# A change to a kernel

A Trainium2 kernel in Tile for eight cores. Each change is traced through the code before it is run; then its result is given, and at the end why.

## The inputs

From the reference program:

~~~python
D_MODEL = 2048
BATCH = 1
SEQ = 256
DEPTH = 2
CHUNK = 64
N_EVEN = (DEPTH + 1) // 2
N_ODD = DEPTH // 2
D_A = D_MODEL // 2
A_HEADS = 8
A_HEAD_DIM = D_A // A_HEADS
CONV_W = 4
LRU_C = 8.0
D_B = D_MODEL // 2
B_GROUPS = 8
B_GROUP_DIM = D_B // B_GROUPS
B_BLOCK = 128
C_HEADS = 8
C_HEAD_DIM = (D_MODEL // 2) // C_HEADS
D_C = C_HEADS * C_HEAD_DIM
SB_QBLOCK = 128
D_D = D_MODEL // 2
POOL_WINDOWS = (2, 4, 8, 16)
D_GROUPS = len(POOL_WINDOWS)
D_GROUP_DIM = D_D // D_GROUPS
D_FF = -(-8 * D_MODEL // (3 * 256)) * 256
ALPHA = (2 * DEPTH) ** 0.25
BETA = (8 * DEPTH) ** -0.25
EPS = 1e-5
kernel_name = "hybrid_rglru_gmlp_stickbreak_pool_deepnorm"
_first_inputs = setup_float32
_narrow_inputs = setup_float32
~~~

The reference program's inputs, by name, type and shape, before any split over the cores:

~~~text
x: bfloat16 [1, 256, 2048]
c: bfloat16 [1, 2048]
ada_w: bfloat16 [2, 2048, 12288]
ada_b: bfloat16 [2, 12288]
norm_g: bfloat16 [2, 2, 2048]
norm_b: bfloat16 [2, 2, 2048]
ffn_w_gate: bfloat16 [2, 2048, 5632]
ffn_w_up: bfloat16 [2, 2048, 5632]
ffn_w_down: bfloat16 [2, 5632, 2048]
ab_w_in: bfloat16 [1, 2048, 4096]
ab_conv_w: bfloat16 [1, 4, 1024]
ab_conv_b: bfloat16 [1, 1024]
ab_w_r: bfloat16 [1, 8, 128, 128]
ab_b_r: bfloat16 [1, 8, 128]
ab_w_i: bfloat16 [1, 8, 128, 128]
ab_b_i: bfloat16 [1, 8, 128]
ab_lambda: bfloat16 [1, 1024]
ab_vnorm_g: bfloat16 [1, 1024]
ab_vnorm_b: bfloat16 [1, 1024]
ab_w_s: bfloat16 [1, 8, 128, 128]
ab_b_s: bfloat16 [1, 8, 128]
ab_w_out: bfloat16 [1, 2048, 2048]
cd_w_in: bfloat16 [1, 2048, 4096]
cd_w_pool: bfloat16 [1, 4, 256, 256]
cd_pool_scale: bfloat16 [1, 1024]
cd_w_out: bfloat16 [1, 2048, 2048]
~~~

## The kernel

This version passes the check below. Parts that the changes do not touch are left out, as marked.

~~~python
from concourse import mybir
import concourse.bass as bass
from concourse.masks import make_identity
BF = mybir.dt.bfloat16
F32 = mybir.dt.float32
ACT = mybir.ActivationFunctionType
OP = mybir.AluOpType
AX = mybir.AxisListType
ALL = ("core_a", "core_b", "hbm")
G8 = [list(range(8))]
ALPHA = 4 ** 0.25
EPS = 1e-5
def input_shard_spec():
    return {
# ... lines 15 to 19 left out
        "cd_w_out": (None, None, ALL),
        "ab_w_r": (None, ALL, None, None),
        "ab_w_i": (None, ALL, None, None),
        "ab_b_r": (None, ALL, None),
        "ab_b_i": (None, ALL, None),
        "ab_lambda": (None, ALL),
        "ab_conv_w": (None, None, ALL),
        "ab_conv_b": (None, ALL),
        "ab_vnorm_g": (None, ALL),
        "ab_vnorm_b": (None, ALL),
        "ab_w_s": (None, ALL, None, None),
        "ab_b_s": (None, ALL, None),
        "norm_g": (None, None, ALL),
        "norm_b": (None, None, ALL),
# ... lines 34 to 40 stand in the diff
    with (
        tc.sbuf_pool(name="const", bufs=1) as cp,
        tc.sbuf_pool(name="wts", bufs=1) as wp,
        tc.sbuf_pool(name="acts", bufs=1) as ap,
        tc.sbuf_pool(name="scr", bufs=2) as sp,
        tc.psum_pool(name="mm", bufs=6) as pm,
        tc.psum_pool(name="aux", bufs=2) as pa,
        tc.manual_schedule(engines={mybir.EngineType.SP, mybir.EngineType.PE, mybir.EngineType.DVE, mybir.EngineType.Activation}),
    ):
        body(tc, nc, pid, ins, outs[0], cp, wp, ap, sp, pm, pa)
def body(tc, nc, pid, ins, out, cp, wp, ap, sp, pm, pa):
    V, S, T, P, SY = nc.vector, nc.scalar, nc.tensor, nc.gpsimd, nc.sync
    def mm():
        return pm.tile([128, 512], F32, name="mm")
    def aux(dt=F32):
        return pa.tile([128, 512 if dt == F32 else 1024], dt, name="aux", tag="aux")
    hist = []
    small = []
    def load(dst, src):
        i = SY.dma_start(out=dst, in_=src)
# ... lines 61 to 67 stand in the diff
                mybir.DependencyInfo(mybir.DependencyClass.Sync, mybir.DependencyReason.DATA),
                reason="keep few loads in flight")
        hist.append(i)
    def load_ada(l, t):
        v = ins["ada_w"][l].rearrange("(p k) (t n) -> p k t n", p=128, t=6)
        ts = []
        for h in range(2):
            t_ = wp.tile([128, 8, 256], BF, name="ada", bufs=6)
            for j in range(2):
                load(t_[:, 4 * j:4 * j + 4, :], v[:, 8 * h + 4 * j:8 * h + 4 * j + 4, t, bass.ds(pid * 256, 256)])
            ts.append(t_)
        return ts
    def load_wout(name):
        v = ins[name][0].rearrange("(k p) n -> p k n", p=128)
        ts = []
        for h in range(4):
            t_ = wp.tile([128, 4, 256], BF, name="wout", bufs=4)
            load(t_[:], v[:, 4 * h:4 * h + 4, :])
            ts.append(t_)
        return ts
    def load_gu(l):
        res = []
        for a, (c0, n) in enumerate(((0, 384), (384, 320))):
            res.append([[], []])
            for c in range(4):
                for h, nm in enumerate(("ffn_w_gate", "ffn_w_up")):
                    t_ = wp.tile([128, 4, n], BF, name=f"gu{a}", bufs=8)
                    load(t_[:], ins[nm][l].rearrange("(k p) n -> p k n", p=128)[:, 4 * c:4 * c + 4, c0:c0 + n])
                    res[-1][h].append(t_)
        return res
    wd5 = wp.tile([128, 2048], BF, name="wd5")
    def load_wd(l):
        ws = []
        for k in range(6):
            n = 128 if k < 5 else 64
            t_ = wp.tile([128, 2048], BF, name="wd", bufs=5) if k < 5 else wd5
            for h in range(2):
                load(t_[0:n, h * 1024:(h + 1) * 1024], ins["ffn_w_down"][l][k * 128:k * 128 + n, h * 1024:(h + 1) * 1024])
            ws.append(t_)
        return ws
# ... lines 108 to 110 left out
    S.dma_start(out=cc16[:], in_=ins["c"][0].rearrange("(p k) -> p k", p=128))
    xo = cp.tile([128, 2, 256], BF, name="xo")
    S.dma_start(out=xo[:], in_=ins["x"][0].rearrange("(t p) d -> p t d", p=128)[:, :, bass.ds(pid * 256, 256)])
    lamc = cp.tile([128, 1], BF, name="lamc")
    S.dma_start(out=lamc[:], in_=ins["ab_lambda"].rearrange("a p -> p a"))
    rowsa = cp.tile([128, 128], BF, name="rowsa")
    V.memset(rowsa[:], 0.0)
    rows = cp.tile([128, 128], BF, name="rows")
    V.memset(rows[:], 0.0)
    adab = ins["ada_b"].rearrange("l (t r) -> (l t) r", t=6)
    for j in range(2):
        S.dma_start(out=rowsa[12 * j:12 * j + 12, :], in_=adab[:, bass.ds(pid * 256 + j * 128, 128)])
    wri = cp.tile([128, 2, 128], BF, name="wri")
    wsr = cp.tile([128, 128], BF, name="wsr")
    small.extend((
        (rows[R_VG:R_VG + 1, :], ins["ab_vnorm_g"][:, :]),
        (rows[R_VB:R_VB + 1, :], ins["ab_vnorm_b"][:, :]),
        (rows[R_BS:R_BS + 1, :], ins["ab_b_s"][0]),
        (rows[R_NG:R_NG + 8, :], ins["norm_g"].rearrange("a b (j n) -> (a b j) n", j=2)),
        (rows[R_NB:R_NB + 8, :], ins["norm_b"].rearrange("a b (j n) -> (a b j) n", j=2)),
        (rows[R_PS:R_PS + 8, :], ins["cd_pool_scale"].rearrange("a (e n) -> (a e) n", e=8)),
        (rows[R_CW:R_CW + 4, :], ins["ab_conv_w"][0]),
        (rows[R_BR:R_BR + 1, :], ins["ab_b_r"][0]),
        (rows[R_BI:R_BI + 1, :], ins["ab_b_i"][0]),
        (rows[R_CB:R_CB + 1, :], ins["ab_conv_b"][:, :]),
        (wri[:, 0, :], ins["ab_w_r"][0, 0]),
        (wri[:, 1, :], ins["ab_w_i"][0, 0]),
        (wsr[:], ins["ab_w_s"][0, 0]),
    ))
    ada_t = {}
    for t in range(2):
        ada_t[0, t] = load_ada(0, t)
    QORD = (3, 0, 1, 2)
    v = ins["ab_w_in"][0].rearrange("(k p) n -> p k n", p=128)
    win0 = wp.tile([128, 2, 4096], BF, name="win")
    for q in QORD:
        for h in range(2):
            c0 = q * 1024 + h * 512
            load(win0[:, :, c0:c0 + 512], v[:, :, c0:c0 + 512])
    ada_t[0, 2] = load_ada(0, 2)
# ... lines 151 to 161 stand in the diff
    S.activation(out=th[:], in_=cc16[:], func=ACT.Tanh, scale=0.5)
    V.tensor_scalar(out=th[:], in0=th[:], scalar1=0.5, scalar2=0.5, op0=OP.mult, op1=OP.add)
    csil = cp.tile([128, 16], BF, name="csil")
    V.tensor_tensor(out=csil[:], in0=th[:], in1=cc16[:], op=OP.mult)
    la = cp.tile([128, 1], F32, name="la")
    S.activation(out=la[:], in_=lamc[:], func=ACT.Softplus, scale=-1.0)
    onf = cp.tile([128, 128], F32, name="onf")
    V.memset(onf[:], 1.0)
    warm = cp.tile([128, 1], F32, name="warm")
    S.activation(out=warm[:], in_=onf[:, 0:1], func=ACT.Gelu_apprx_tanh)
    onb = cp.tile([128, 1], BF, name="onb")
    V.memset(onb[:], 1.0)
    nhalf = cp.tile([128, 2], F32, name="nhalf")
    V.memset(nhalf[:], -0.5)
    px = aux(BF)
    for j in range(2):
        for t in range(2):
            T.transpose(px[:, j * 256 + t * 128: j * 256 + t * 128 + 128], xo[:, t, j * 128:(j + 1) * 128], idb[:])
    ax = ap.tile([128, 2, 256], F32, name="ax", bufs=1)
    V.tensor_scalar(out=ax[:].rearrange("p a b -> p (a b)"), in0=px[:, 0:512], scalar1=ALPHA, scalar2=None, op0=OP.mult)
    adav = cp.tile([128, 2, 6, 2], F32, name="adav")
    def ada(l, t):
        aw = ada_t[l, t]
        pz = aux()
        r0 = 6 * l + t
        T.matmul(pz[:, 0:2], lhsT=rowsa[:], rhs=idb[:, r0:r0 + 13:12], start=True, stop=True)
        for k in range(16):
            for j in range(2):
                T.matmul(pz[:, j:j + 1], lhsT=aw[k // 8][:, k % 8, j * 128:(j + 1) * 128], rhs=csil[:, k:k + 1],
                         start=False, stop=True, skip_group_check=True)
        V.tensor_copy(out=adav[:, l, t, :], in_=pz[:, 0:2])
    def ng(l, s):
        return con["vecs"][:, R_NG + 4 * l + 2 * s:R_NG + 4 * l + 2 * s + 2]
    def nb(l, s):
        return con["vecs"][:, R_NB + 4 * l + 2 * s:R_NB + 4 * l + 2 * s + 2]
    def make_G(l, s):
        la_, t0 = (l, 3) if s == 0 else (l + 1, 0)
        gv = cp.tile([128, 3, 2], F32, name=f"gv{l}{s}")
        V.scalar_tensor_tensor(out=gv[:, 0, :], in0=adav[:, la_, t0 + 1, :], scalar=1.0, in1=ng(l, s), op0=OP.add, op1=OP.mult)
        V.scalar_tensor_tensor(out=gv[:, 1, :], in0=adav[:, la_, t0 + 1, :], scalar=1.0, in1=nb(l, s), op0=OP.add, op1=OP.mult)
        V.tensor_tensor(out=gv[:, 1, :], in0=gv[:, 1, :], in1=adav[:, la_, t0, :], op=OP.add)
        V.tensor_scalar(out=gv[:, 2, :], in0=gv[:, 0, :], scalar1=-1.0, scalar2=None, op0=OP.mult)
        return gv
    def gate1p(l, t):
        g = cp.tile([128, 2], F32, name=f"g1p{l}{t}")
        V.tensor_scalar(out=g[:], in0=adav[:, l, t, :], scalar1=1.0, scalar2=None, op0=OP.add)
        return g
    con = {}
    def consts1():
        pv = aux(BF)
        T.transpose(pv[:, 0:128], rows[:], idb[:])
        vecs = cp.tile([128, 128], F32, name="vecs")
        V.tensor_copy(out=vecs[:], in_=pv[:, 0:128])
        pbc = aux()
        for i, r in enumerate((R_VG, R_VB, R_BS)):
            T.matmul(pbc[:, i * 128:(i + 1) * 128], lhsT=idb[:, r:r + 1].broadcast_to([128, 128]), rhs=rows[:], start=True, stop=True)
        vgb = cp.tile([128, 2, 128], BF, name="vgb")
        V.tensor_copy(out=vgb[:].rearrange("p a b -> p (a b)"), in_=pbc[:, 0:256])
        bsb = cp.tile([128, 128], F32, name="bsb")
        V.tensor_copy(out=bsb[:], in_=pbc[:, 256:384])
        pw = aux(BF)
        T.transpose(pw[:, 0:128], wsr[:], idb[:])
        wst = cp.tile([128, 128], BF, name="wst")
        V.tensor_copy(out=wst[:], in_=pw[:, 0:128])
        V.memset(wst[64:128, 0:64], 0.0)
        con.update(vecs=vecs, vgb=vgb, bsb=bsb, wst=wst)
    def consts2():
        vecs = con["vecs"]
        Kp = cp.tile([128, 2], F32, name="Kp")
        V.tensor_scalar(out=Kp[:, 0:1], in0=la[:], scalar1=4.0, scalar2=None, op0=OP.mult)
        V.tensor_scalar(out=Kp[:, 1:2], in0=la[:], scalar1=-4.0, scalar2=None, op0=OP.mult)
        hb = cp.tile([128, 2], F32, name="hb")
        V.tensor_scalar(out=hb[:], in0=vecs[:, R_BR:R_BR + 2], scalar1=0.5, scalar2=None, op0=OP.mult)
        cdg = cp.tile([128, 4, 128], BF, name="cdg")
        for j in range(4):
            V.tensor_scalar(out=cdg[:, j, :], in0=idb[:], scalar1=vecs[:, R_CW + j:R_CW + j + 1], scalar2=None, op0=OP.mult)
        ngb = cp.tile([128, 2, 8], F32, name="ngb")
        V.tensor_scalar(out=ngb[:, 0, :], in0=vecs[:, R_NG:R_NG + 8], scalar1=ALPHA, scalar2=None, op0=OP.mult)
        V.tensor_scalar(out=ngb[:, 1, :], in0=vecs[:, R_NB:R_NB + 8], scalar1=ALPHA, scalar2=None, op0=OP.mult)
        con.update(Kp=Kp, hb=hb, cdg=cdg, ngb=ngb)
    ada(0, 0)
    ada(0, 1)
    sc1 = cp.tile([128, 2], F32, name="sc1")
    V.tensor_scalar(out=sc1[:], in0=adav[:, 0, 1, :], scalar1=1.0, scalar2=None, op0=OP.add)
    hT = ap.tile([128, 2, 256], BF, name="hT", tag="mb", bufs=1)
# ... lines 247 to 253 stand in the diff
    for b in (0, 2):
# ... lines 255 to 261 stand in the diff
    P.memset(act5[64:128, :], 0.0)
    P.memset(wd5[64:128, :], 0.0)
    def stats_finish(rcv, n):
        tot = sp.tile([128, 4], F32, name="tot")
        V.tensor_reduce(out=tot[:], in_=rcv[:].rearrange("p r s -> p s r"), axis=AX.X, op=OP.add)
        mrs = sp.tile([128, 6], F32, name="mrs")
        V.tensor_scalar(out=mrs[:, 0:4], in0=tot[:], scalar1=1.0 / n, scalar2=None, op0=OP.mult)
        m2 = sp.tile([128, 2], F32, name="m2")
        V.tensor_tensor(out=m2[:], in0=mrs[:, 0:2], in1=mrs[:, 0:2], op=OP.mult)
        V.tensor_tensor(out=m2[:], in0=mrs[:, 2:4], in1=m2[:], op=OP.subtract)
        V.tensor_scalar(out=m2[:], in0=m2[:], scalar1=0.0, scalar2=EPS, op0=OP.max, op1=OP.add)
        P.tensor_tensor(out=mrs[:, 4:6], in0=m2[:], in1=nhalf[:], op=OP.pow)
        return mrs
    def residual_bufs():
# ... lines 276 to 282 stand in the diff
        for j in range(2):
            V.tensor_copy(out=snd[:, j, 256:257], in_=gv[:, 2, j:j + 1])
            V.tensor_copy(out=snd[:, j, 257:258], in_=gv[:, 1, j:j + 1])
        for j in range(2):
            V.scalar_tensor_tensor(out=r[:, j, :], in0=prs(j), scalar=g1p[:, j:j + 1], in1=ax[:, j, :], op0=OP.mult, op1=OP.add)
# ... lines 288 to 293 stand in the diff
        st = ap.tile([128, 4], F32, name="st", bufs=2)
        pst = aux()
        for j in range(2):
            V.tensor_copy(out=rb[:, 0, j, :], in_=r[:, j, :])
            S.activation(out=rb[:, 1, j, :], in_=r[:, j, :], func=ACT.Square)
        for q in range(2):
            for t in range(2):
                for j in range(2):
                    T.matmul(pst[:, 2 * q + t:2 * q + t + 1], lhsT=rb[:, q, j, t * 128:(t + 1) * 128], rhs=onb[:, 0:1],
                             start=j == 0, stop=j == 1)
        V.tensor_copy(out=st[:], in_=pst[:, 0:4])
        i_ = cc.remote_dma_broadcast_einops(ste[:], st[:], remote_sem=sem, repeat="R p f -> S p R f")
        cc.wait_inc(sem, i_, acquire=[ste[:]])
    def stats_bcast(ste):
        mrs = stats_finish(ste, 2048)
        dg = sp.tile([128, 4, 128], F32, name="dg", bufs=1)
        for q, c in enumerate((0, 1, 4, 5)):
            V.tensor_scalar(out=dg[:, q, :], in0=idf[:], scalar1=mrs[:, c:c + 1], scalar2=None, op0=OP.mult)
        pb = aux()
        T.matmul(pb[:], lhsT=onf[:], rhs=dg[:].rearrange("p a b -> p (a b)"), start=True, stop=True)
        mb = ap.tile([128, 2, 256], F32, name="mb", tag="mb", bufs=1)
        V.tensor_copy(out=mb[:, 0, :], in_=pb[:, 0:256])
        S.activation(out=mb[:, 1, :], in_=pb[:, 256:512], func=ACT.Copy)
        return mb
    def next_ax(r, mb, l, s):
        ax = ap.tile([128, 2, 256], F32, name="ax", bufs=1)
        V.tensor_tensor(out=ax[:], in0=r[:], in1=mb[:, 0:1, :].broadcast_to([128, 2, 256]), op=OP.subtract)
        V.tensor_tensor(out=ax[:], in0=ax[:], in1=mb[:, 1:2, :].broadcast_to([128, 2, 256]), op=OP.mult)
        for j in range(2):
            c = 4 * l + 2 * s + j
            V.tensor_scalar(out=ax[:, j, :], in0=ax[:, j, :], scalar1=ngb[:, 0, c:c + 1], scalar2=ngb[:, 1, c:c + 1],
                            op0=OP.mult, op1=OP.add)
        return ax
    def ln_tile(ps, mb, a=0, b=128, shift=0):
        z1 = sp.tile([128, 256], F32, name="z1", bufs=2)
        V.scalar_tensor_tensor(out=z1[a:b, :], in0=mb[a:b, 0, :], scalar=ps[a:b, 256:257], in1=ps[a:b, 0:256], op0=OP.mult, op1=OP.add)
        z2 = sp.tile([128, 256], F32, name="z2", bufs=2)
        V.tensor_tensor(out=z2[a - shift:b - shift, :], in0=z1[a:b, :], in1=mb[a:b, 1, :], op=OP.mult)
        return z2
    def half_k(pt, w, rcv, j):
        for R in range(8):
            T.matmul(pt[:, 0:258], lhsT=w(2 * R + j), rhs=rcv[:, j, R, :], start=(j == 0 and R == 0), stop=(j == 1 and R == 7))
    def ffn_hidden(rcv, ste, gu):
        act = ap.tile([128, 5, 256], BF, name="act", bufs=1)
        gl = ap.tile([128, 16, 128], BF, name="gl", tag="gl", bufs=1)
        def wsl(h, m):
            return lambda k: gu[m // 3][h][k // 4][:, k % 4, (m % 3) * 128:(m % 3) * 128 + 128]
        def epilogue(m, pg, pu, mb):
            bc = sp.tile([128, 2], F32, name="bc", bufs=3)
            S.activation(out=bc[:, 0:1], in_=pg[:, 257:258], func=ACT.Copy)
            S.activation(out=bc[:, 1:2], in_=pu[:, 257:258], func=ACT.Copy)
            zg = ln_tile(pg, mb)
            sg = sp.tile([128, 256], F32, name="sg", bufs=1)
            S.activation(out=sg[:], in_=zg[:], func=ACT.Silu, bias=bc[:, 0:1])
            zu = ln_tile(pu, mb)
            V.scalar_tensor_tensor(out=act[:, m, :], in0=zu[:], scalar=bc[:, 1:2], in1=sg[:], op0=OP.add, op1=OP.mult)
        first = [mm() for _ in range(6)]
        for c in range(4):
            for i in range(6):
                w = wsl(i % 2, i // 2)
                for k in range(4 * c, 4 * c + 4):
                    T.matmul(first[i][:, 0:258], lhsT=w(k), rhs=rcv[:, k % 2, k // 2, :], start=k == 0, stop=k == 15)
            if c == 1:
                mb = stats_bcast(ste)
        for m in range(3):
            epilogue(m, first[2 * m], first[2 * m + 1], mb)
        for c in range(4):
            for h in range(2):
                V.tensor_copy(out=gl[:, 4 * c:4 * c + 4, h * 64:(h + 1) * 64], in_=gu[1][h][c][:, :, 256:320])
        for m in range(3, 5):
            pts = [mm(), mm()]
            for h in range(2):
                for j in range(2):
                    half_k(pts[h], wsl(h, m), rcv, j)
            epilogue(m, pts[0], pts[1], mb)
        pt = mm()
        for j in range(2):
            half_k(pt, lambda k: gl[:, k, :], rcv, j)
        bc = sp.tile([128, 2], F32, name="bc", bufs=3)
        S.activation(out=bc[0:64, 0:1], in_=pt[0:64, 257:258], func=ACT.Copy)
        S.activation(out=bc[0:64, 1:2], in_=pt[64:128, 257:258], func=ACT.Copy)
        zg = ln_tile(pt, mb, 0, 64)
        sg = sp.tile([128, 256], F32, name="sg", bufs=1)
        S.activation(out=sg[0:64, :], in_=zg[0:64, :], func=ACT.Silu, bias=bc[0:64, 0:1])
        zu = ln_tile(pt, mb, 64, 128, 64)
        V.scalar_tensor_tensor(out=act5[0:64, :], in0=zu[0:64, :], scalar=bc[0:64, 1:2], in1=sg[0:64, :], op0=OP.add, op1=OP.mult)
        return act, mb
    def ffn_bufs():
# ... lines 382 to 388 stand in the diff
                         start=k == 0, stop=k == 5)
        def evac(pd, j, s_):
            if s_ % 2 == 0:
                V.tensor_copy(out=snd2[:, j, s_, :], in_=pd[:, 0:256])
            else:
                S.activation(out=snd2[:, j, s_, :], in_=pd[:, 0:256], func=ACT.Copy)
        for j in range(2):
            s0 = 0
            if j == 0:
                s0 = 5
                pds = [mm() for _ in range(s0)]
                for s_ in range(s0):
                    part(pds[s_], 2 * s_, range(5))
                for s_ in range(s0):
                    part(pds[s_], 2 * s_, (5,))
                    evac(pds[s_], 0, s_)
            for s_ in range(s0, 8):
                pd = mm()
                part(pd, 2 * s_ + j, range(6))
# ... lines 408 to 414 stand in the diff
                T.matmul(pr[:, 0:256], lhsT=idb[:], rhs=rc2[:, j, R, :], start=R == 0, stop=R == 7)
            return pr[:, 0:256]
        return prs
    def out_proj(yev, qs, wks):
        pts = [mm(), mm()]
        for i, q in enumerate(qs):
            for j in range(2):
                for R in range(8):
                    T.matmul(pts[j][:, 0:256], lhsT=wks(q, R, j), rhs=yev[q][:, R, :], start=i == 0 and R == 0, stop=i == 1 and R == 7)
        return lambda j: pts[j][:, 0:256]
    def zin(i):
        return zr[i // 2][:, i % 2]
# ... lines 427 to 433 stand in the diff
                ps = mm()
                for h in range(2):
# ... lines 436 to 452 stand in the diff
            for R in range(8):
                T.matmul(pvb[:, t * 128:(t + 1) * 128], lhsT=zin(0)[:, R, t * 128:(t + 1) * 128], rhs=idb[:], start=R == 0, stop=R == 7)
        vg = ap.tile([128, 2, 128], F32, name="vg")
        vst = ap.tile([128, 4], F32, name="vst")
        for t in range(2):
            S.activation(out=vg[:, t, :], in_=pvb[:, t * 128:(t + 1) * 128], func=ACT.Gelu_apprx_tanh, accum_out=vst[:, t:t + 1])
        for t in range(2):
# ... lines 460 to 467 stand in the diff
        xap = ap.tile([128, 260], BF, name="xap", tag="mg")
        V.memset(xap[:, 0:4], 0.0)
        V.tensor_copy(out=xap[:, 4:260], in_=pxa[:, 0:256])
        pcv = aux()
        for j in range(4):
            T.matmul(pcv[:, 0:256], lhsT=cdg[:, j, :], rhs=xap[:, 1 + j:257 + j], start=j == 0, stop=j == 3)
        xc = ap.tile([128, 256], BF, name="xc")
        V.tensor_scalar(out=xc[:], in0=pcv[:, 0:256], scalar1=vecs[:, R_CB:R_CB + 1], scalar2=None, op0=OP.add)
        pri = aux()
        for q in range(2):
            T.matmul(pri[:, q * 256:(q + 1) * 256], lhsT=wri[:, q, :], rhs=xc[:], start=True, stop=True)
        tri = ap.tile([128, 2, 256], F32, name="tri", tag="ma")
        for q in range(2):
            S.activation(out=tri[:, q, :], in_=pri[:, q * 256:(q + 1) * 256], func=ACT.Tanh, scale=0.5, bias=hb[:, q:q + 1])
        av = sp.tile([128, 256], F32, name="av", bufs=1)
        S.activation(out=av[:], in_=tri[:, 0, :], func=ACT.Exp, scale=Kp[:, 1:2], bias=Kp[:, 1:2])
        Tt = ap.tile([128, 256], F32, name="Tt", tag="mc")
        S.activation(out=Tt[:], in_=tri[:, 0, :], func=ACT.Tanh, scale=Kp[:, 0:1], bias=Kp[:, 0:1])
        qd = sp.tile([128, 256], F32, name="qd", bufs=1)
        V.tensor_tensor(out=qd[:], in0=av[:], in1=av[:], op=OP.mult)
        V.scalar_tensor_tensor(out=qd[:], in0=qd[:], scalar=1.0, in1=Tt[:], op0=OP.add, op1=OP.mult)
        S.activation(out=qd[:], in_=qd[:], func=ACT.Sqrt, scale=0.25)
        ix = sp.tile([128, 256], F32, name="ix", bufs=1)
        V.scalar_tensor_tensor(out=ix[:], in0=tri[:, 1, :], scalar=1.0, in1=xc[:], op0=OP.add, op1=OP.mult)
        pga, pub = mm(), mm()
        for i, pt in ((2, pga), (3, pub)):
            for R in range(8):
                T.matmul(pt[:, 0:256], lhsT=idb[:], rhs=zin(i)[:, R, :], start=R == 0, stop=R == 7)
        gga = ap.tile([128, 256], F32, name="gga", tag="md")
        S.activation(out=gga[:], in_=pga[:, 0:256], func=ACT.Gelu_apprx_tanh)
        gub = ap.tile([128, 256], F32, name="gub", tag="me")
        S.activation(out=gub[:], in_=pub[:, 0:256], func=ACT.Gelu_apprx_tanh)
        mrs = stats_finish(vse, 1024)
        vn = ap.tile([128, 2, 128], BF, name="vn")
        for t in range(2):
            V.tensor_scalar(out=vn[:, t, :], in0=vg[:, t, :], scalar1=mrs[:, t:t + 1], scalar2=mrs[:, 4 + t:5 + t],
                            op0=OP.subtract, op1=OP.mult)
        V.tensor_tensor(out=vn[:], in0=vn[:], in1=vgb[:, 0:1, :].broadcast_to([128, 2, 128]), op=OP.mult)
        V.tensor_tensor(out=vn[:], in0=vn[:], in1=vgb[:, 1:2, :].broadcast_to([128, 2, 128]), op=OP.add)
        psv = aux()
        for t in range(2):
            T.matmul(psv[:, t * 128:(t + 1) * 128], lhsT=vn[:, t, :], rhs=wst[:], start=True, stop=True)
        V.tensor_tensor(out=ix[:], in0=ix[:], in1=qd[:], op=OP.mult)
        hs = sp.tile([128, 256], F32, name="hs", bufs=1)
        V.tensor_tensor_scan(out=hs[:], data0=av[:], data1=ix[:], initial=0.0, op0=OP.mult, op1=OP.add)
        V.tensor_tensor(out=ycol[:, 0, :], in0=hs[:], in1=gga[:], op=OP.mult)
        sv = sp.tile([128, 2, 128], F32, name="sv", tag="qd", bufs=1)
        V.tensor_tensor(out=sv[:], in0=psv[:, 0:256].rearrange("p (a b) -> p a b", a=2),
# ... lines 516 to 531 stand in the diff
    wsel = cp.tile([128, 1], F32, name="wsel")
    V.tensor_copy(out=wsel[:], in_=wtab[:, bass.ds(pid, 1)])
    tms = sp.tile([128, 256], F32, name="tms", tag="z1", bufs=2)
    P.iota(tms[:], pattern=[[1, 256]], base=0, channel_multiplier=-1, allow_small_or_imprecise_dtypes=True)
    icn = sp.tile([128, 256], F32, name="icn", tag="z2", bufs=2)
    P.iota(icn[:], pattern=[[1, 256]], base=1, channel_multiplier=0, allow_small_or_imprecise_dtypes=True)
    V.tensor_scalar(out=icn[:], in0=icn[:], scalar1=wsel[:, 0:1], scalar2=None, op0=OP.min)
    V.reciprocal(out=icn[:], in_=icn[:])
    bge = sp.tile([128, 256], F32, name="bge", tag="z2", bufs=2)
    V.tensor_scalar(out=bge[:], in0=tms[:], scalar1=0.0, scalar2=None, op0=OP.is_ge)
    V.scalar_tensor_tensor(out=bge[:], in0=tms[:], scalar=wsel[:, 0:1], in1=bge[:], op0=OP.is_lt, op1=OP.mult)
    band = cp.tile([128, 384], BF, name="band")
    bnf = sp.tile([128, 256], F32, name="bnf", tag="z1", bufs=2)
    V.tensor_tensor(out=bnf[:], in0=bge[:], in1=icn[:], op=OP.mult)
    V.tensor_tensor(out=band[:, 0:128], in0=bnf[:, 0:128], in1=idf[:], op=OP.subtract)
# ... lines 547 to 560 stand in the diff
    def between0():
        res["ax"] = next_ax(r, mb, 0, 0)
        for l, t in ((0, 5), (1, 0), (1, 1)):
# ... lines 564 to 573 stand in the diff
    wd1 = load_wd(1)
    ada_t[1, 5] = load_ada(1, 5)
    def zw(q):
        return lambda k: win1[:, k, q * 128:(q + 1) * 128]
    rcv0, ste0 = rcv, ste
    ycol = ap.tile([128, 2, 256], BF, name="ycol", bufs=2)
    yev = ap.tile([128, 2, 8, 256], BF, name="yev", tag="ev8", bufs=4)
    rcv, ste = residual_bufs()
    with tc.collective(replica_groups=G8, shared_outs=[yev[:], rcv[:], ste[:]], sems=5) as cc:
# ... lines 583 to 634 stand in the diff
        T.matmul(ppl[:, 128:256], lhsT=pvt[:, 0, 1, :], rhs=band[:, 256:384], start=False, stop=True)
# ... lines 636 to 642 stand in the diff
        T.matmul(pav[:, 128:256], lhsT=pvt[:, 1, 1, :], rhs=wT[:, 256:384], start=False, stop=True)
# ... lines 644 to 657 stand in the diff
        r = residual_norm(cc, cc.sems[2:5], prs, ax, g1p, gv10, rcv, ste)
    snd2, rc2 = ffn_bufs()
    act, mb = ffn_hidden(rcv, ste, gu1)
    res = {}
# ... lines 662 to 681 stand in the diff
            po = mm()
            for j in range(2):
                T.transpose(po[:, j * 128:j * 128 + 128], r[:, j, t * 128:(t + 1) * 128], idf[:])
            sq = sp.tile([128, 256], F32, name="sq", tag="z1", bufs=2)
            S.activation(out=sq[:], in_=po[:, 0:256], func=ACT.Square, accum_out=st[:, 2 + t:3 + t])
            V.tensor_reduce(out=st[:, t:t + 1], in_=po[:, 0:256], axis=AX.X, op=OP.add)
            res[t] = po
        i_ = cc.remote_dma_broadcast_einops(ste[:], st[:], remote_sem=cc.sems[2], repeat="R p f -> S p R f")
        cc.wait_inc(cc.sems[2], i_, acquire=[ste[:]])
        for t in range(2):
            V.tensor_tensor(out=rg[:, t, :], in0=res[t][:, 0:256], in1=gb[:, 0, :], op=OP.mult)
        mrs = stats_finish(ste, 2048)
        nm = sp.tile([128, 2], F32, name="nm")
        V.scalar_tensor_tensor(out=nm[:], in0=mrs[:, 0:2], scalar=-1.0, in1=mrs[:, 4:6], op0=OP.mult, op1=OP.mult)
        ot = ap.tile([128, 2, 256], BF, name="ot", tag="me")
        for t in range(2):
            z1 = sp.tile([128, 256], F32, name="z1", bufs=2)
            V.scalar_tensor_tensor(out=z1[:], in0=gb[:, 0, :], scalar=nm[:, t:t + 1], in1=gb[:, 1, :], op0=OP.mult, op1=OP.add)
            V.scalar_tensor_tensor(out=ot[:, t, :], in0=rg[:, t, :], scalar=mrs[:, 4 + t:5 + t], in1=z1[:], op0=OP.mult, op1=OP.add)
            i_ = cc.remote_dma_broadcast_einops(oev[:, t], ot[:, t], remote_sem=cc.sems[3 + t], repeat="R p f -> S p R f")
            cc.wait_inc(cc.sems[3 + t], i_, acquire=[oev[:, t]])
        for t in range(2):
            SY.dma_start(out=out[0, t * 128:(t + 1) * 128, :].rearrange("p (r n) -> p r n", r=8), in_=oev[:, t])
~~~

## The check

Each version is built for the chip and then run in the instruction-level simulator with its race detector on. The run must end, and the outputs must be finite and agree with the reference within bounds. A version can fail by a data race, a semaphore race, a deadlock, NaN or inf, wrong values, a read of memory that it has not written, or a refusal by the build. The simulator fills memory that was never written with NaN and refuses most reads of bytes that still belong to an earlier tile. Tile gives a tile its slot at its first write; tiles of one tag take their slots in the order in which the code first writes them, while other ready work may be reordered; a deadlock over slots is found when the kernel is built.

## Change 1, to the kernel above

~~~diff
--- before.py
+++ after.py
@@ -34,7 +34,6 @@
     }
 R_VG, R_VB, R_BS = 0, 32, 64
 R_ADA, R_NG, R_NB, R_PS, R_CW, R_BR, R_BI, R_LAM, R_CB = 1, 33, 41, 65, 73, 77, 78, 79, 80
-MEMKEEP = 4
 def kernel(tc, ins, outs):
     nc = tc.nc
     pid = nc.partition_id()
@@ -61,7 +60,10 @@
         if len(hist) > 2 and small:
             SY.dma_start(out=small[0][0], in_=small[0][1])
             small.pop(0)
-        keep = MEMKEEP if len(hist) > 20 else 8
+        n = 1
+        for d in dst.shape:
+            n *= d
+        keep = 8 if len(hist) <= 20 else 3 if n > 170000 else 4
         if len(hist) >= keep:
             tc.add_manual_dep(
                 i.ins, hist[-keep].ins.name,
@@ -151,11 +153,8 @@
     wout = load_wout("ab_w_out")
     ada_t[0, 3] = load_ada(0, 3)
     ada_t[0, 4] = load_ada(0, 4)
+    zs = [wp.tile([128, 8, 256], BF, name="zs", tag="wd", bufs=5) for _ in range(4)]
     gu0 = load_gu(0)
-    wd0 = load_wd(0)
-    ada_t[0, 5] = load_ada(0, 5)
-    ada_t[1, 0] = load_ada(1, 0)
-    ada_t[1, 1] = load_ada(1, 1)
     idb = cp.tile([128, 128], BF, name="idb")
     V.tensor_copy(out=idb[:], in_=idf[:])
     th = sp.tile([128, 16], F32, name="thc", bufs=1)
@@ -247,7 +246,6 @@
     for j in range(2):
         V.tensor_scalar(out=hT[:, j, :], in0=px[:, j * 256:(j + 1) * 256], scalar1=sc1[:, j:j + 1],
                         scalar2=adav[:, 0, 0, j:j + 1], op0=OP.mult, op1=OP.add)
-    zs = [ap.tile([128, 2, 8, 256], BF, name="zs", tag="ev8", bufs=4) for _ in range(2)]
     zr = [ap.tile([128, 2, 8, 256], BF, name="zr", tag="ev8", bufs=4) for _ in range(2)]
     mneg = cp.tile([128, 3, 128], BF, name="mneg")
     P.memset(mneg[:], 0.0)
@@ -255,7 +253,7 @@
         P.affine_select(out=mneg[:, b, :], in_=mneg[:, b, :], pattern=[[1, 128]], compare_op=OP.is_gt, fill=-1e30,
                         base=0, channel_multiplier=-1)
     nu = cp.tile([128, 2, 128], F32, name="nu")
-    P.memset(nu[:], -1.0)
+    P.memset(nu[:], -(128.0 ** 0.5))
     P.affine_select(out=nu[:, 0, :], in_=nu[:, 0, :], pattern=[[-1, 128]], compare_op=OP.is_ge, fill=0.0,
                     base=0, channel_multiplier=1)
     act5 = cp.tile([128, 256], BF, name="act5")
@@ -276,7 +274,7 @@
         rcv = ap.tile([128, 2, 8, 258], BF, name="rcv", tag="ev8", bufs=4)
         ste = ap.tile([128, 8, 4], F32, name="ste", bufs=2)
         return rcv, ste
-    def residual_norm(cc, sems, prs, ax, g1p, gv, rcv, ste):
+    def residual_norm(cc, sems, prs, ax, g1p, gv, rcv, ste, between=lambda: None):
         r = ap.tile([128, 2, 256], F32, name="r", bufs=1)
         snd = ap.tile([128, 2, 258], BF, name="snd", bufs=2)
         rb = ap.tile([128, 2, 2, 256], BF, name="rbf", bufs=1)
@@ -288,6 +286,8 @@
             S.activation(out=snd[:, j, 0:256], in_=r[:, j, :], func=ACT.Copy, scale=gv[:, 0, j:j + 1])
             i_ = cc.remote_dma_broadcast_einops(rcv[:, j], snd[:, j], remote_sem=sems[j], repeat="R p f -> S p R f")
             cc.wait_inc(sems[j], i_, acquire=[rcv[:, j]])
+            if j == 0:
+                between()
         stats_send(cc, sems[2], r, rb, ste)
         return r
     def stats_send(cc, sem, r, rb, ste):
@@ -382,7 +382,7 @@
         snd2 = ap.tile([128, 2, 8, 256], BF, name="snd2", tag="ev8", bufs=4)
         rc2 = ap.tile([128, 2, 8, 256], BF, name="rc2", tag="ev8", bufs=4)
         return snd2, rc2
-    def ffn_down(cc, sems, act, wd, snd2, rc2, between):
+    def ffn_down(cc, sems, act, wd, snd2, rc2, mid):
         def part(pd, dt_, ks):
             for k in ks:
                 T.matmul(pd[:, 0:256], lhsT=wd[k][:, dt_ * 128:(dt_ + 1) * 128], rhs=act[:, k, :] if k < 5 else act5[:],
@@ -408,7 +408,8 @@
                 evac(pd, j, s_)
             i_ = cc.remote_dma_broadcast_einops(rc2[:, j], snd2[:, j], remote_sem=sems[j], rearrange="R p S f -> S p R f")
             cc.wait_inc(sems[j], i_, acquire=[rc2[:, j]])
-        between()
+            if j == 0:
+                mid()
         def prs(j):
             pr = mm()
             for R in range(8):
@@ -427,7 +428,8 @@
     vse = ap.tile([128, 8, 4], F32, name="vse")
     ycol = ap.tile([128, 2, 256], BF, name="ycol", bufs=2)
     yev = [ap.tile([128, 8, 256], BF, name="yev0", tag=g, bufs=1) for g in ("gl", "wp")]
-    with tc.collective(replica_groups=G8, shared_outs=[zr[0][:], zr[1][:], vse[:], yev[0][:], yev[1][:]], sems=7) as cc:
+    rcv, ste = residual_bufs()
+    with tc.collective(replica_groups=G8, shared_outs=[zr[0][:], zr[1][:], vse[:], yev[0][:], yev[1][:], rcv[:], ste[:]], sems=8) as cc:
         for i, q in enumerate(QORD):
             a, b = i // 2, i % 2
             for s2 in range(4):
@@ -436,17 +438,24 @@
                     c0 = q * 1024 + (2 * s2 + h) * 128
                     for j in range(2):
                         T.matmul(ps[:, h * 256:(h + 1) * 256], lhsT=win0[:, j, c0:c0 + 128], rhs=hT[:, j, :], start=j == 0, stop=j == 1)
-                dst = zs[a][:, b, 2 * s2:2 * s2 + 2, :].rearrange("p a b -> p (a b)")
+                dst = zs[i][:, 2 * s2:2 * s2 + 2, :].rearrange("p a b -> p (a b)")
                 if s2 % 2 == 0:
                     V.tensor_copy(out=dst, in_=ps[:])
                 else:
                     S.activation(out=dst, in_=ps[:], func=ACT.Copy)
-            i_ = cc.remote_dma_broadcast_einops(zr[a][:, b], zs[a][:, b], remote_sem=cc.sems[i], rearrange="R p S f -> S p R f")
-            cc.wait_inc(cc.sems[i], i_, acquire=[zr[a][:, b]])
+            i_ = cc.remote_dma_broadcast_einops(zr[a][:, b], zs[i][:], remote_sem=cc.sems[min(i, 2)], rearrange="R p S f -> S p R f")
+            if i < 2:
+                cc.wait_inc(cc.sems[i], i_, acquire=[zr[a][:, b]])
+            elif i == 3:
+                cc.wait_inc(cc.sems[2], 2 * i_, acquire=[zr[a][:]])
             if i == 1:
                 consts1()
             if i == 2:
                 consts2()
+        wd0 = load_wd(0)
+        ada_t[0, 5] = load_ada(0, 5)
+        ada_t[1, 0] = load_ada(1, 0)
+        ada_t[1, 1] = load_ada(1, 1)
         vecs, vgb, bsb, wst, Kp, hb, cdg, ngb = (con[n] for n in ("vecs", "vgb", "bsb", "wst", "Kp", "hb", "cdg", "ngb"))
         pvb = mm()
         for t in range(2):
@@ -460,8 +469,8 @@
             vsq = sp.tile([128, 128], F32, name="vsq", bufs=1)
             V.scalar_tensor_tensor(out=vsq[:], in0=vg[:, t, :], scalar=1.0, in1=vg[:, t, :], op0=OP.mult, op1=OP.mult,
                                    accum_out=vst[:, 2 + t:3 + t])
-        i_ = cc.remote_dma_broadcast_einops(vse[:], vst[:], remote_sem=cc.sems[4], repeat="R p f -> S p R f")
-        cc.wait_inc(cc.sems[4], i_, acquire=[vse[:]])
+        i_ = cc.remote_dma_broadcast_einops(vse[:], vst[:], remote_sem=cc.sems[3], repeat="R p f -> S p R f")
+        cc.wait_inc(cc.sems[3], i_, acquire=[vse[:]])
         pxa = mm()
         for R in range(8):
             T.matmul(pxa[:, 0:256], lhsT=idb[:], rhs=zin(1)[:, R, :], start=R == 0, stop=R == 7)
@@ -516,16 +525,14 @@
                         in1=bsb[:].unsqueeze(1).broadcast_to([128, 2, 128]), op=OP.add)
         V.tensor_tensor(out=ycol[:, 1, :], in0=sv[:].rearrange("p a b -> p (a b)"), in1=gub[:], op=OP.mult)
         for q in (0, 1):
-            i_ = cc.remote_dma_broadcast_einops(yev[q][:], ycol[:, q, :], remote_sem=cc.sems[5 + q], repeat="R p f -> S p R f")
-            cc.wait_inc(cc.sems[5 + q], i_, acquire=[yev[q][:]])
-    rcv, ste = residual_bufs()
-    with tc.collective(replica_groups=G8, shared_outs=[rcv[:], ste[:]], sems=3) as cc:
+            i_ = cc.remote_dma_broadcast_einops(yev[q][:], ycol[:, q, :], remote_sem=cc.sems[4], repeat="R p f -> S p R f")
+        cc.wait_inc(cc.sems[4], 2 * i_, acquire=[yev[0][:], yev[1][:]])
         for t in range(2, 5):
             ada(0, t)
         gv00 = make_G(0, 0)
         g1p = gate1p(0, 2)
         prs = out_proj(yev, (0, 1), lambda q, R, j: wout[2 * q + R // 4][:, R % 4, j * 128:(j + 1) * 128])
-        r = residual_norm(cc, cc.sems, prs, ax, g1p, gv00, rcv, ste)
+        r = residual_norm(cc, cc.sems[5:8], prs, ax, g1p, gv00, rcv, ste)
     wtab = cp.tile([128, 8], F32, name="wtab")
     for g in range(4):
         P.memset(wtab[:, 2 * g:2 * g + 2], float(2 << g))
@@ -547,14 +554,14 @@
     V.tensor_copy(out=band[:, 128:256], in_=bnf[:, 128:256])
     V.tensor_tensor(out=bnf[:, 0:128], in0=bge[:, 0:128], in1=icn[:, 128:256], op=OP.mult)
     V.tensor_tensor(out=band[:, 256:384], in0=bnf[:, 0:128], in1=idf[:], op=OP.subtract)
+    wout1 = load_wout("cd_w_out")
+    wpool = ap.tile([128, 4, 2, 256], BF, name="wpool", tag="wp", bufs=1)
+    load(wpool[:], ins["cd_w_pool"][0].rearrange("g (a p) e -> p g a e", p=128))
     win1 = wp.tile([128, 16, 512], BF, name="win1", tag="win")
     v = ins["cd_w_in"][0].rearrange("(k p) (t n) -> p k t n", p=128, t=4)
     for q in (1, 0, 3, 2):
         for h in range(4):
             load(win1[:, 4 * h:4 * h + 4, q * 128:(q + 1) * 128], v[:, 4 * h:4 * h + 4, q, bass.ds(pid * 128, 128)])
-    wout1 = load_wout("cd_w_out")
-    wpool = ap.tile([128, 4, 2, 256], BF, name="wpool", tag="wp", bufs=1)
-    load(wpool[:], ins["cd_w_pool"][0].rearrange("g (a p) e -> p g a e", p=128))
     snd2, rc2 = ffn_bufs()
     act, mb = ffn_hidden(rcv, ste, gu0)
     res = {}
@@ -564,10 +571,33 @@
             ada(l, t)
         res["gv"] = make_G(0, 1)
         res["g1p"] = gate1p(0, 5)
+    wf = ap.tile([128, 8, 256], BF, name="wf", tag="gl", bufs=1)
+    wgt = {}
+    def fold_t(g):
+        wgt[g] = sp.tile([128, 2, 2, 128], BF, name="wgt", bufs=2)
+        pt = aux(BF)
+        for e in range(2):
+            for a in range(2):
+                T.transpose(pt[:, e * 256 + a * 128:e * 256 + a * 128 + 128], wpool[:, g, a, e * 128:(e + 1) * 128], idb[:])
+        for e in range(2):
+            V.tensor_scalar(out=wgt[g][:, e].rearrange("p a b -> p (a b)"), in0=pt[:, e * 256:(e + 1) * 256],
+                            scalar1=vecs[:, R_PS + 2 * g + e:R_PS + 2 * g + e + 1], scalar2=None, op0=OP.mult)
+    def fold_m(g):
+        pt = mm()
+        for a in range(2):
+            for e in range(2):
+                T.matmul(pt[:, a * 256:(a + 1) * 256], lhsT=wgt[g][:, e, a, :], rhs=wout1[2 + g // 2][:, (2 * g + e) % 4, :], start=e == 0, stop=e == 1)
+        S.activation(out=wf[:, 2 * g:2 * g + 2, :].rearrange("p a b -> p (a b)"), in_=pt[:], func=ACT.Copy)
+    def fold():
+        fold_t(0)
+        for g in range(4):
+            if g < 3:
+                fold_t(g + 1)
+            fold_m(g)
     rcv, ste = residual_bufs()
     with tc.collective(replica_groups=G8, shared_outs=[rc2[:], rcv[:], ste[:]], sems=5) as cc:
         prs = ffn_down(cc, cc.sems[0:2], act, wd0, snd2, rc2, between0)
-        r = residual_norm(cc, cc.sems[2:5], prs, res["ax"], res["g1p"], res["gv"], rcv, ste)
+        r = residual_norm(cc, cc.sems[2:5], prs, res["ax"], res["g1p"], res["gv"], rcv, ste, fold)
     for t in range(2, 5):
         ada_t[1, t] = load_ada(1, t)
     gu1 = load_gu(1)
@@ -583,52 +613,40 @@
         zz = mm()
         T.matmul(zz[:, 0:384], lhsT=idb[:], rhs=mneg[:].rearrange("p a b -> p (a b)"), start=True, stop=True)
         pk, pq, pp, pvv = mm(), mm(), mm(), mm()
-        for j in range(2):
-            for pt, q in ((pk, 1), (pq, 0), (pp, 3), (pvv, 2)):
-                half_k(pt, zw(q), rcv0, j)
+        for pt, q, j in ((pk, 1, 0), (pq, 0, 0), (pp, 3, 0), (pvv, 2, 0), (pk, 1, 1), (pq, 0, 1)):
+            half_k(pt, zw(q), rcv0, j)
         mb = stats_bcast(ste0)
-        def finish(ps, scale, dt, name):
+        half_k(pp, zw(3), rcv0, 1)
+        half_k(pvv, zw(2), rcv0, 1)
+        ada(1, 2)
+        ada(1, 3)
+        def finish(ps, name):
+            bc = sp.tile([128, 1], F32, name="bz", bufs=4)
+            S.activation(out=bc[:], in_=ps[:, 257:258], func=ACT.Copy)
             z = ln_tile(ps, mb)
-            o = ap.tile([128, 256], dt, name=name)
-            V.tensor_scalar(out=o[:], in0=z[:], scalar1=ps[:, 257:258], scalar2=scale, op0=OP.add, op1=OP.mult)
+            o = ap.tile([128, 256], BF, name=name)
+            S.activation(out=o[:], in_=z[:], func=ACT.Identity, bias=bc[:])
             return o
-        kT = finish(pk, 1.0, BF, "kT")
-        qT = finish(pq, 128 ** -0.5, BF, "qT")
-        wf = ap.tile([128, 8, 256], BF, name="wf", tag="gl", bufs=1)
-        wgt = {}
-        def fold_t(g):
-            wgt[g] = sp.tile([128, 2, 2, 128], BF, name="wgt", bufs=2)
-            pt = aux(BF)
-            for e in range(2):
-                for a in range(2):
-                    T.transpose(pt[:, e * 256 + a * 128:e * 256 + a * 128 + 128], wpool[:, g, a, e * 128:(e + 1) * 128], idb[:])
-            for e in range(2):
-                V.tensor_scalar(out=wgt[g][:, e].rearrange("p a b -> p (a b)"), in0=pt[:, e * 256:(e + 1) * 256],
-                                scalar1=vecs[:, R_PS + 2 * g + e:R_PS + 2 * g + e + 1], scalar2=None, op0=OP.mult)
-        def fold_m(g):
-            pt = mm()
-            for a in range(2):
-                for e in range(2):
-                    T.matmul(pt[:, a * 256:(a + 1) * 256], lhsT=wgt[g][:, e, a, :], rhs=wout1[2 + g // 2][:, (2 * g + e) % 4, :], start=e == 0, stop=e == 1)
-            S.activation(out=wf[:, 2 * g:2 * g + 2, :].rearrange("p a b -> p (a b)"), in_=pt[:], func=ACT.Copy)
         pvt = ap.tile([128, 2, 2, 128], BF, name="pvt")
         def to_tok(i, src):
             ptr = aux(BF)
             for t in range(2):
                 T.transpose(ptr[:, t * 128:t * 128 + 128], src[:, t * 128:(t + 1) * 128], idb[:])
             V.tensor_copy(out=pvt[:, i].rearrange("p b c -> p (b c)"), in_=ptr[:, 0:256])
-        kT = finish(pk, 1.0, BF, "kT")
-        qT = finish(pq, 128 ** -0.5, BF, "qT")
+        sc = 128 ** -0.5
+        kT = finish(pk, "kT")
+        qT = finish(pq, "qT")
         T.matmul(zz[:, 0:256], lhsT=kT[:, 0:128], rhs=qT[:], start=False, stop=True, skip_group_check=True)
         T.matmul(zz[:, 256:384], lhsT=kT[:, 128:256], rhs=qT[:, 128:256], start=False, stop=True, skip_group_check=True)
         spm = ap.tile([128, 384], F32, name="spm")
-        S.activation(out=spm[:], in_=zz[:, 0:384], func=ACT.Softplus)
-        to_tok(0, finish(pp, 1.0, BF, "pT"))
+        S.activation(out=spm[:], in_=zz[:, 0:384], func=ACT.Softplus, scale=sc)
+        to_tok(0, finish(pp, "pT"))
         T.matmul(zz[:, 0:256], lhsT=nu[:, 0, :], rhs=spm[:, 0:256], start=False, stop=True, skip_group_check=True)
         T.matmul(zz[:, 128:256], lhsT=nu[:, 1, :], rhs=spm[:, 256:384], start=False, stop=True, skip_group_check=True)
         T.matmul(zz[:, 256:384], lhsT=nu[:, 0, :], rhs=spm[:, 256:384], start=False, stop=True, skip_group_check=True)
+        to_tok(1, finish(pvv, "vT"))
         wT = ap.tile([128, 384], BF, name="wT", tag="me")
-        S.activation(out=wT[:], in_=zz[:, 0:384], func=ACT.Exp)
+        S.activation(out=wT[:], in_=zz[:, 0:384], func=ACT.Exp, scale=sc)
         ppl = mm()
         T.matmul(ppl[:, 0:128], lhsT=pvt[:, 0, 0, :], rhs=band[:, 0:128], start=True, stop=True)
         T.matmul(ppl[:, 128:256], lhsT=pvt[:, 0, 0, :], rhs=band[:, 128:256], start=True, stop=False)
@@ -636,7 +654,6 @@
         V.tensor_copy(out=ycol[:, 1, :], in_=ppl[:, 0:256])
         i_ = cc.remote_dma_broadcast_einops(yev[:, 1], ycol[:, 1, :], remote_sem=cc.sems[1], repeat="R p f -> S p R f")
         cc.wait_inc(cc.sems[1], i_, acquire=[yev[:, 1]])
-        to_tok(1, finish(pvv, 1.0, BF, "vT"))
         pav = mm()
         T.matmul(pav[:, 0:128], lhsT=pvt[:, 1, 0, :], rhs=wT[:, 0:128], start=True, stop=True)
         T.matmul(pav[:, 128:256], lhsT=pvt[:, 1, 0, :], rhs=wT[:, 128:256], start=True, stop=False)
@@ -644,14 +661,8 @@
         V.tensor_copy(out=ycol[:, 0, :], in_=pav[:, 0:256])
         i_ = cc.remote_dma_broadcast_einops(yev[:, 0], ycol[:, 0, :], remote_sem=cc.sems[0], repeat="R p f -> S p R f")
         cc.wait_inc(cc.sems[0], i_, acquire=[yev[:, 0]])
-        fold_t(0)
-        for g in range(4):
-            if g < 3:
-                fold_t(g + 1)
-            fold_m(g)
+        ada(1, 4)
         ax = next_ax(r, mb, 0, 1)
-        for t in range(2, 5):
-            ada(1, t)
         gv10 = make_G(1, 0)
         g1p = gate1p(1, 2)
         prs = out_proj([yev[:, 0], yev[:, 1]], (1, 0), lambda q, R, j: wf[:, R, j * 128:(j + 1) * 128] if q else wout1[R // 4][:, R % 4, j * 128:(j + 1) * 128])
@@ -662,20 +673,22 @@
     def between1():
         res["ax"] = next_ax(r, mb, 1, 0)
         ada(1, 5)
+        pgb = aux()
+        for i, c in enumerate((R_NG + 6, R_NG + 7, R_NB + 6, R_NB + 7)):
+            T.matmul(pgb[:, i * 128:(i + 1) * 128], lhsT=idb[:, c:c + 1].broadcast_to([128, 128]), rhs=rows[:], start=True, stop=True)
+        gb = ap.tile([128, 2, 256], F32, name="gb", tag="ma")
+        S.activation(out=gb[:].rearrange("p a b -> p (a b)"), in_=pgb[:], func=ACT.Copy)
+        res["gb"] = gb
+        res["g1p"] = gate1p(1, 5)
     ste = ap.tile([128, 8, 4], F32, name="ste", bufs=2)
     oev = ap.tile([128, 2, 8, 256], BF, name="oev", tag="ev8", bufs=4)
     with tc.collective(replica_groups=G8, shared_outs=[rc2[:], ste[:], oev[:]], sems=5) as cc:
         prs = ffn_down(cc, cc.sems[0:2], act, wd1, snd2, rc2, between1)
         ax = res["ax"]
-        g1p = gate1p(1, 5)
+        g1p, gb = res["g1p"], res["gb"]
         r = ap.tile([128, 2, 256], F32, name="r", bufs=1)
         for j in range(2):
             V.scalar_tensor_tensor(out=r[:, j, :], in0=prs(j), scalar=g1p[:, j:j + 1], in1=ax[:, j, :], op0=OP.mult, op1=OP.add)
-        pgb = aux()
-        for i, c in enumerate((R_NG + 6, R_NG + 7, R_NB + 6, R_NB + 7)):
-            T.matmul(pgb[:, i * 128:(i + 1) * 128], lhsT=idb[:, c:c + 1].broadcast_to([128, 128]), rhs=rows[:], start=True, stop=True)
-        gb = ap.tile([128, 2, 256], F32, name="gb", tag="ma")
-        S.activation(out=gb[:].rearrange("p a b -> p (a b)"), in_=pgb[:], func=ACT.Copy)
         st = ap.tile([128, 4], F32, name="st", bufs=2)
         rg = ap.tile([128, 2, 256], F32, name="rg", tag="ax", bufs=1)
         for t in range(2):
~~~

### Trace

1. Hunks in order.
 - `MEMKEEP` goes; `load` computes `n` from `dst.shape` and picks `keep` 8, 3 or 4.
 - `zs` becomes four tiles [128,8,256] in `wp` under tag "wd" (bufs=5); wd0 and three ada loads move into the first collective.
 - `nu` becomes -(128**0.5).
 - `residual_norm` gains `between`; `ffn_down` calls `mid` after j == 0.
 - The first two collectives merge, with 8 semaphores; sems[2] and sems[4] each take two broadcasts.
 - `wout1` and `wpool` load before `win1`.
 - The fold moves into the second collective.
 - The third collective reorders `half_k` and `ada`; `finish` ends on ScalarE.
 - `between1` builds `gb` and `g1p`.

2. `load`. [128,4,384] gives n = 196608, so keep 3; [128,4,256] gives 131072, so keep 4. At len(hist) = 21 the index `hist[-3]` exists. The dependency points at an earlier DMA on the same SP queue, so no cycle. `n` is local, and no `MEMKEEP` reader remains in print.

3. Does tag "wd" hold up? A zs tile is 8*256*2 = 4096 B, a wd tile 2048*2 = 4096 B. First writes are zs[0]..zs[3], by the copies at i = 0..3, then wd k=0 in the fifth slot, and k=1..4 in slots whose zs has been sent. The wd0 loads stand after the broadcast loop in the code, so their order agrees with the slot order. Each zs[i] is written for s2 = 0..3 in columns 2*s2 to 2*s2+1, so all eight are filled before the send. k=5 goes to `wd5` rows 0:64; `P.memset(wd5[64:128, :], 0.0)` covers the others.

4. Can SP block something the first collective needs? ada slots are 6, two per load: (0,0),(0,1),(0,2) fill them; (0,3),(0,4) follow `ada(0,0)`, `ada(0,1)`. `ada_t[0,5]` waits for `ada(0,2)` on PE, behind yev. What PE needs up to there (win0, wout, ada 0,2..0,4) is queued earlier on SP. Could a broadcast or a wait sit on SP behind that load? The passing version queued the same `ada_t[0,5]` load ahead of every broadcast and already made it wait for `ada(0,2)`; a broadcast on SP would have closed that cycle there, so none does.

5. sems[2]: i=2 and i=3 both use `cc.sems[min(i, 2)]`, and the only wait is `cc.wait_inc(cc.sems[2], 2 * i_, acquire=[zr[a][:]])`. Can one broadcast's increments with part of the other's meet it? The wait asks for the sum of everything the two ever post, so no proper subset suffices. This is the hazard the Trainium skill's DMA page describes for a shared semaphore, where a threshold short of the full sum can pass early; here it is the full sum. At i=3, a = 1, so all of zr[1] is acquired; `zin(2)` and `zin(3)` are zr[1][:,0] and [:,1], while `zin(0)`, `zin(1)` come under sems[0], sems[1].

6. sems[4]: q=0,1 broadcast, then one wait of `2 * i_` acquires yev[0] and yev[1]; `out_proj` reads only after it. vse has sems[3], and `cc.sems[5:8]` gives three to `residual_norm`: 0,1,2,3,4,5,6,7, eight in all.

7. Merged collective: may a fast core write `rcv` on a slow one early? `rcv` and `ste` are in the entry's `shared_outs`. In ev8 (4 slots) the order is zr0, zr1, rcv, so rcv takes a fresh slot, and ste is the first of two. No earlier owner remains there. At the second collective rc2 takes the fourth slot, rcv2 a zr slot last read by PE before the residual, and snd2 the other zr slot. Three live plus the old rcv, four in all.

8. `mid` at j = 0. `between0` reads r, mb and ngb, writes `ax` (bufs=1, old one consumed in the residual), and runs `ada(0,5)`, `(1,0)`, `(1,1)`. Their loads wait for `ada(0,2)`, `(0,3)`, `(0,4)`, all earlier on PE. `res["ax"]`, `res["gv"]`, `res["g1p"]` are set before `residual_norm(... res["ax"] ...)` is evaluated, as `ffn_down` has returned. `r` is not rebound before the call.

9. Fold inside `residual_norm`. It reads `wout1`, `wpool`, `vecs`, `wgt`. `wout1` waits for wout's last read in `out_proj`; `wpool` (tag "wp") for yev[1], also read last there; both precede on PE. `wf` takes "gl" after yev0 and ffn's `gl`, both finished; the next `gl` comes in the second `ffn_hidden`, after the `out_proj` that reads wf. wgt bufs=2: fold_t(2) follows fold_m(0), fold_t(3) follows fold_m(1). PSUM: the `prs` result for j = 0 is read by V before the fold, so six mm and two aux slots turn over.

10. Scaling. kT and qT are unscaled, so zz holds raw scores plus mneg. Softplus with `scale=sc` sees sc*z. Then nu adds -sqrt(128) times the sum, and Exp with sc gives sc*z minus the sum, as before. Masked entries become about -8.8e28; softplus tends to 0 and exp to 0, finite. The later zz matmuls keep `start=False` on columns the first matmul set, which fits the PSUM page's accumulate rule.

11. `finish`: bc is fp32 [128,1] copied from PSUM column 257, a legal per-partition bias; Identity of z + bc equals the old add with scale 1. `bz` has four buffers for four calls. mm tiles: zz, pk, pq, pp, pvv, ppl make six, and pav reuses pk's slot after kT.

12. `half_k`: pk and pq get j=0 then j=1 before `stats_bcast`; pp and pvv get j=1 after. Each bank starts once and stops once, and all finish before their `finish`. `ada(1,2)`, `(1,3)`, `(1,4)` precede `make_G(1, 0)`, which reads adav entries 3 and 4, and `gate1p(1, 2)`. Their tiles wait for `ada(0,5)`, `(1,0)`, `(1,1)`, run in `mid`. `to_tok(1, ...)` now precedes wT but still writes pvt before pav reads it.

13. `between1`: gb under "ma" is written from pgb by ScalarE, and `res["gb"]` is read after `ffn_down`. `gate1p(1, 5)` follows `ada(1,5)`, whose load waits on `ada(1,2)`. rg takes "ax" after V's last read of ax, as the code orders it.

14. Space: `bz` adds a few small tiles, and ev8 keeps four slots; growth is slight.

15. Weighing: no fault found. The riskiest new access is the wd0 load into slots just broadcast from as zs; it is closed by the shared `tag="wd", bufs=5`, under which wd waits for the zs readers, the broadcasts. Lines left out and the builder's handling of two broadcasts under one wait leave some doubt. The forecast is a pass.

Verdict before the run: it passes the check (chance of passing: 82 in 100).

### Result

The version passed the check.

## Why change 1 passed

A near version deadlocked:

~~~text
concourse.bass_interp.DeadlockException: Deadlock detected!
Tile mm_435 (needed by I-436, InstMatmult from kernel.py::444) is waiting for a slot of tag 'mm' (without tag= or offset=, a tile's tag is its name) of pool 'mm' (bufs=6); all of that tag's slots are held by mm_397, mm_403, mm_409, mm_415, mm_423, mm_429.
Tile zs_368 (needed by I-408, InstActivation from kernel.py::449) is waiting for a slot of tag 'wd' of pool 'wts' (bufs=5); all of that tag's slots are held by wd_233, wd_236, wd_239, wd_242, wd_245.
[cut]
~~~

From that version to this one:

~~~diff
--- before.py
+++ after.py
@@ -154,9 +154,6 @@
     ada_t[0, 3] = load_ada(0, 3)
     ada_t[0, 4] = load_ada(0, 4)
+    zs = [wp.tile([128, 8, 256], BF, name="zs", tag="wd", bufs=5) for _ in range(4)]
     gu0 = load_gu(0)
-    wd0 = load_wd(0)
-    ada_t[0, 5] = load_ada(0, 5)
-    ada_t[1, 0] = load_ada(1, 0)
-    ada_t[1, 1] = load_ada(1, 1)
     idb = cp.tile([128, 128], BF, name="idb")
     V.tensor_copy(out=idb[:], in_=idf[:])
@@ -250,5 +247,4 @@
         V.tensor_scalar(out=hT[:, j, :], in0=px[:, j * 256:(j + 1) * 256], scalar1=sc1[:, j:j + 1],
                         scalar2=adav[:, 0, 0, j:j + 1], op0=OP.mult, op1=OP.add)
-    zs = [wp.tile([128, 8, 256], BF, name="zs", tag="wd", bufs=5) for _ in range(4)]
     zr = [ap.tile([128, 2, 8, 256], BF, name="zr", tag="ev8", bufs=4) for _ in range(2)]
     mneg = cp.tile([128, 3, 128], BF, name="mneg")
@@ -457,4 +453,8 @@
             if i == 2:
                 consts2()
+        wd0 = load_wd(0)
+        ada_t[0, 5] = load_ada(0, 5)
+        ada_t[1, 0] = load_ada(1, 0)
+        ada_t[1, 1] = load_ada(1, 1)
         vecs, vgb, bsb, wst, Kp, hb, cdg, ngb = (con[n] for n in ("vecs", "vgb", "bsb", "wst", "Kp", "hb", "cdg", "ngb"))
         pvb = mm()
~~~

The weak place is tag "wd". The change puts four `zs` tiles into its five slots: `tag="wd", bufs=5`. `load_wd` first-writes five tiles of that tag, k = 0 to 4, and their last readers are in `ffn_down`.

The deciding rule comes from the check's description: a slot goes to a tile at its first write, and tiles of one tag are first written in code order. Here the copies into `zs[i]` precede `wd0 = load_wd(0)`, which stands after the broadcast loop. So `zs` takes four slots and wd k = 0 the fifth. For their slots the other four wd tiles wait only for the `zs` broadcasts.

In the near version `load_wd(0)` stood before the loop. The message shows wd_233, wd_236, wd_239, wd_242 and wd_245 holding all five slots while I-408 waits for zs_368. The wd tiles are freed only in `ffn_down`, which needs data derived from the `zs` broadcasts. The six held mm tiles are likely the `ps` tiles that could not be evacuated into `zs`, so mm_435 waits too.

The diff moves both the `tile()` call and the load. By that rule the `tile()` call changes nothing by itself, so the load is the move that counts. The kernel before the change was protected by giving `zs` tag "ev8". It could therefore load wd0 early.

On a chip. No chip run of this version is shown, and a pass in the simulator leaves that open.

The trace in hindsight. Step 3 decided it: four `zs` first writes, then wd in the fifth slot, with "The wd0 loads stand after the broadcast loop in the code".

Step 15 credits the shared tag, which stops an overwrite; the near version has the same tag line and deadlocks, so the order in step 3 is what prevents that.

Step 7's slot assignment in ev8 and step 11's reuse of pk's slot are guesses about placement. Step 4 infers from the passing code that no broadcast sits on SP; the issuing queue is not printed.

The result settles, for the simulator, the doubt about two broadcasts under one wait: eight senders adding 2 each give 16 per broadcast, so 2 * 16 = 32 is the whole total on each of sems[2] and sems[4].

To carry over. When a change moves a tile into a tag that another set of tiles already fills, write out the first writes of that tag in code order, and check that no later tile finds all of the tag's slots held by earlier tiles that are freed only by work that depends on it.
